# A change to a kernel

A Trainium2 kernel in Tile. Each change is traced through the code before it is run; then its result is given, and at the end why.

## The inputs

From the reference program:

~~~python
D_MODEL = 1024
BATCH = 1
SEQ = 2048
DEPTH = 1
N_MIXERS = 3
HEAD_DIM = 64
N_HEADS = D_MODEL // HEAD_DIM
REL_BUCKETS = 32
REL_MAX_DIST = 2048
Q_BLOCK = 128
LN_EPS = 1e-5
GLA_HEADS = 4
GLA_DK = D_MODEL // 2 // GLA_HEADS
GLA_DV = D_MODEL // GLA_HEADS
GLA_GATE_RANK = 16
GLA_TAU = 16.0
GLA_CHUNK = 64
GLA_IN = 2 * GLA_HEADS * GLA_DK + 2 * GLA_HEADS * GLA_DV + GLA_GATE_RANK
NSA_KV_GROUPS = 4
NSA_Q_PER_KV = N_HEADS // NSA_KV_GROUPS
CMP_LEN = 32
CMP_STRIDE = 16
CMP_HIDDEN = 256
SEL_LEN = 64
SEL_TOP = 16
WIN_LEN = 512
NSA_IN = N_HEADS * HEAD_DIM + 6 * NSA_KV_GROUPS * HEAD_DIM + 3 * N_HEADS
DIL_GROUPS = ((128, 1), (512, 4), (2048, 16))
DIL_IN = len(DIL_GROUPS) * 3 * N_HEADS * HEAD_DIM
D_FF = 2816
CONV_W = 3
DN_ALPHA = (2 * DEPTH) ** 0.25
DN_BETA = (8 * DEPTH) ** -0.25
kernel_name = "hybrid_gla_nsa_dilated_deepnorm"
_drawn_inputs = setup_inputs
def setup_inputs(seed: int = 0) -> dict:
    key = jax.random.key(seed)
    keys = iter(jax.random.split(key, 32))
    def nrm(shape, std):
        return std * jax.random.normal(next(keys), shape, jnp.float32)
    n_a, n_b, n_c = (len(range(m, DEPTH, N_MIXERS)) for m in range(N_MIXERS))
    D = D_MODEL
    hd = N_HEADS * HEAD_DIM
    return {
        'x': nrm((BATCH, SEQ, D), 1.0),
        'c': nrm((BATCH, D), 1.0),
        'rel_table': nrm((REL_BUCKETS, N_HEADS), 0.5),
        'mod_w': nrm((DEPTH, 2, D, 3 * D), 0.5 * D ** -0.5),
        'mod_b': nrm((DEPTH, 2, 3 * D), 0.02),
        'ln_g': 1.0 + nrm((DEPTH, 2, D), 0.02),
        'ln_b': nrm((DEPTH, 2, D), 0.02),
        'gla_w_in': nrm((n_a, D, GLA_IN), D ** -0.5),
        'gla_w_a2': nrm((n_a, GLA_GATE_RANK, GLA_HEADS * GLA_DK), GLA_GATE_RANK ** -0.5),
        'gla_b_a': nrm((n_a, GLA_HEADS * GLA_DK), 0.1),
        'gla_norm_g': 1.0 + nrm((n_a, GLA_DV), 0.02),
        'gla_w_o': nrm((n_a, GLA_HEADS * GLA_DV, D), DN_BETA * (GLA_HEADS * GLA_DV) ** -0.5),
        'nsa_w_in': nrm((n_b, D, NSA_IN), D ** -0.5),
        'nsa_cmp_pe': nrm((n_b, 2, CMP_LEN, HEAD_DIM), 0.1),
        'nsa_cmp_w1': nrm((n_b, 2, CMP_LEN * HEAD_DIM, CMP_HIDDEN), (CMP_LEN * HEAD_DIM) ** -0.5),
        'nsa_cmp_b1': nrm((n_b, 2, CMP_HIDDEN), 0.02),
        'nsa_cmp_w2': nrm((n_b, 2, CMP_HIDDEN, HEAD_DIM), CMP_HIDDEN ** -0.5),
        'nsa_w_o': nrm((n_b, hd, D), DN_BETA * hd ** -0.5),
        'dil_w_in': nrm((n_c, D, DIL_IN), D ** -0.5),
        'dil_w_o': nrm((n_c, hd, D), DN_BETA * hd ** -0.5),
        'ffn_w_up': nrm((DEPTH, D, 2 * D_FF), D ** -0.5),
        'ffn_conv_w': nrm((DEPTH, CONV_W, D_FF), CONV_W ** -0.5),
        'ffn_conv_b': nrm((DEPTH, D_FF), 0.02),
        'ffn_w_down': nrm((DEPTH, D_FF, D), DN_BETA * D_FF ** -0.5),
    }
def setup_inputs(seed=0):
    import zlib
    import numpy as np
    out = dict(_drawn_inputs(seed))
    spreads = {}
    factors = {'gla_b_a': 3.161, 'gla_norm_g': 21.464, 'ffn_conv_b': 8.0}
    for name, (base, spread) in spreads.items():
        noise = np.random.default_rng([zlib.crc32(name.encode()), seed]).standard_normal(out[name].shape)
        drawn = base * np.exp(spread * noise) if base else spread * noise
        out[name] = __import__('jax').numpy.asarray(drawn.astype(out[name].dtype))
    for name, factor in factors.items():
        out[name] = (out[name] * factor).astype(out[name].dtype)
    return out
~~~

## The kernel

This version passes the check below. Parts that the changes do not touch are left out, as marked.

~~~python
from contextlib import ExitStack
import concourse.bass as bass
import concourse.tile as tile
from concourse import mybir
from concourse.masks import make_identity
from concourse._compat import with_exitstack
F32 = mybir.dt.float32
F32R = mybir.dt.float32r
U32 = mybir.dt.uint32
AF = mybir.ActivationFunctionType
ALU = mybir.AluOpType
PSUM = bass.MemoryType.PSUM
DRAM = bass.MemoryType.DRAM
P = 128
D = 1024
S = 2048
KT = D // P
NH = 4
DV = 256
TB = 512
NTB = S // TB
CH = 64
DFF = 2816
NJ = DFF // P
# ... lines 25 to 31 left out
def kernel_body(
    ctx: ExitStack,
# ... lines 34 to 48 left out
    wup: bass.AP,
    cw: bass.AP,
    cb: bass.AP,
    wdn: bass.AP,
    out: bass.AP,
):
    nc = tc.nc
# ... lines 56 to 65 stand in the diff
        tc.add_manual_dep(later.ins, earlier.ins.name,
                          mybir.DependencyInfo(mybir.DependencyClass.NoSync, mybir.DependencyReason.DATA),
                          reason="issue order")
    def load_later(dst, src):
        order(load(dst, src), stream_loads[-1])
    def psum(tag, bufs=1):
# ... lines 72 to 77 stand in the diff
        if "last" in accs:
            order(nc.scalar.copy(h, src), accs["last"])
        else:
            nc.scalar.copy(h, src)
        return nc.vector.tensor_tensor(l, src if lsrc is None else lsrc, h.bitcast(F32), op=ALU.subtract)
    def mm3(po, a, b, first, last, resumed=False):
        nc.tensor.matmul(po, a[0], b[0], start=first, stop=False, skip_group_check=resumed)
        nc.tensor.matmul(po, a[0], b[1], start=False, stop=False, skip_group_check=resumed)
        nc.tensor.matmul(po, a[1], b[0], start=False, stop=last, skip_group_check=resumed)
# ... lines 87 to 93 left out
    def load_unit():
        raw = raw_tile()
        stream_loads.append(load(raw, stream[len(stream_loads)][0]))
        loaded.append(raw)
    def issue(n):
        while len(issued) < min(n, len(stream)):
            if not loaded:
                load_unit()
            raw = loaded.pop(0)
# ... lines 103 to 109 stand in the diff
        n = taken[0]
        taken[0] += 1
        issue(n + 1 + ahead[0])
        return issued[n]
    c_sb = const.tile([P, KT], F32, name="c_sb")
    load(c_sb, cT)
    mbs_sb = const.tile([P, 2, KT, 2], F32, name="mbs_sb")
    load(mbs_sb, mbs)
    cs = const.tile([P, KT], F32, name="cs")
    nc.scalar.activation(cs, c_sb, AF.Silu)
# ... lines 120 to 137 left out
    ba_sb = const.tile([P, NH], F32, name="ba_sb")
    ng_sb = const.tile([P, 2], F32, name="ng_sb")
    cw_sb = const.tile([P, NJ, 3], F32, name="cw_sb")
    cb_sb = const.tile([P, NJ], F32, name="cb_sb")
    halo = const.tile([P, NJ, 2], F32, name="halo")
    A2 = const.tile([P, KT], F32, name="A2")
    B2 = const.tile([P, KT], F32, name="B2")
# ... lines 145 to 150 stand in the diff
        raws = []
        for hf in range(2):
            raws.append(raw_tile("mraw"))
            load(raws[-1], mws[s, kt, hf])
        return raws
    def mod_cols(s, kts, raws=None, pool=True, after=None):
        raws = raws or [mod_load(s, kt) for kt in kts]
        for kt in kts:
            accs[s, kt] = t2p.tile([P, 2, 256], F32, tag="t2", name="macc")
        early, late = (3, 7) if after is None else (1, 3)
        for dk in range(KT):
            sc = cs[:, dk:dk + 1]
            for kt, raw in zip(kts, raws):
                acc = accs[s, kt]
                wk = raw[dk // 4].rearrange("p (k c) -> p k c", k=4)[:, dk % 4]
                if dk == 0:
                    i0 = nc.vector.tensor_scalar(acc[:, 0], wk, sc, None, op0=ALU.mult)
                    if after is not None:
                        order(i0, after)
                elif pool and dk == early:
                    nc.gpsimd.tensor_scalar(acc[:, 1], wk, sc, None, op0=ALU.mult)
                elif pool and dk == late:
                    tmp = smp.tile([P, 256], F32, tag="mtmp", name="mtmp", bufs=1)
                    nc.gpsimd.tensor_scalar(tmp, wk, sc, None, op0=ALU.mult)
                    nc.gpsimd.tensor_tensor(acc[:, 1], acc[:, 1], tmp, op=ALU.add)
                else:
                    accs["last"] = nc.vector.scalar_tensor_tensor(acc[:, 0], wk, sc, acc[:, 0],
                                                                  op0=ALU.mult, op1=ALU.add)
        for kt in kts:
            acc = accs[s, kt]
            if pool:
                (nc.gpsimd if after is None else nc.vector).tensor_tensor(acc[:, 1], acc[:, 0], acc[:, 1], op=ALU.add)
            accs[s, kt] = acc[:, 1 if pool else 0]
    def mod_fin(s, kt):
        acc = accs.pop((s, kt))
        pm = psum("w", 4)
# ... lines 187 to 189 left out
    def gate_step(s, dk, gs):
        if dk == 0:
            gs["acc"] = actp.tile([P, D], F32, tag="act", name="gacc")
        acc = gs["acc"]
        raw = raw_tile("graw")
        load(raw, mwg[s, dk])
        if dk == 0:
            nc.vector.tensor_scalar(acc, raw, cs[:, 0:1], None, op0=ALU.mult)
        else:
            nc.vector.scalar_tensor_tensor(acc, raw, cs[:, dk:dk + 1], acc, op0=ALU.mult, op1=ALU.add)
    def gate_end(s, G, gs):
        load(G, mbg[s:s + 1].partition_broadcast(P))
        for hf in range(2):
            pm = psum("w", 4)
# ... lines 204 to 209 stand in the diff
        steps.setdefault(u, []).append((fn, a))
    def tick():
        u = pos[0]
        pos[0] += 1
        for fn, a in steps.pop(u, []):
# ... lines 215 to 221 stand in the diff
            for pr in range(4):
                raw = raw_tile("xraw")
                load(raw, xT[tb, pr])
                for k in range(2):
                    kt = 2 * pr + k
                    r = raw[:, k * 512:k * 512 + 512]
                    nc.vector.tensor_scalar(r, r, md[:, 0, kt, 1:2], md[:, 0, kt, 0:1], op0=ALU.mult, op1=ALU.add)
                    t = act_tile("xm")
                    split(t[:, 0], t[:, 1], r)
                    xm.append(t)
            return xm
        G1 = ab.tile([P, D], F32, name="G1")
        def fold_G1(half):
            def f(raw):
                rv = raw.rearrange("p (k c) -> p k c", k=2)
                g = G1[:, None, half * 512:half * 512 + 512].to_broadcast([P, 2, 512])
                nc.gpsimd.tensor_tensor(rv, rv, g, op=ALU.mult)
            return f
        start = {}
        def start_loads(pr):
            w = [[actp.tile([P, 1024], F32, tag="act", name="mraw") for hf in range(2)] for i in range(2)]
# ... lines 243 to 249 stand in the diff
            stream.append((wab[n], None if n < 24 else fold_G1((n - 24) // 4)))
        start_loads(0)
        war = t2p.tile([P, KT, 16], F32, tag="t2", name="war")
        load(war, wa)
        for n in range(3):
            load_unit()
# ... lines 256 to 258 left out
        load(ba_sb, ba)
        load(ng_sb, ng)
        waw = ab.tile([P, KT, 96], F32R, name="waw")
        for r in range(3):
            order(nc.scalar.copy(waw[:, :, r * 32:r * 32 + 16], war), acc_last)
            nc.vector.tensor_tensor(waw[:, :, r * 32 + 16:r * 32 + 32], war,
                                    waw[:, :, r * 32:r * 32 + 16].bitcast(F32), op=ALU.subtract)
        w2s = ab.tile([96, 512], F32R, name="w2s")
        def make_w2s():
            w2r = t2p.tile([96, 512], F32, tag="t2", name="w2r")
            load(w2r, wa2)
            order(nc.scalar.copy(w2s, w2r), accs["last"])
            nc.vector.tensor_tensor(w2s[64:96], w2r[64:96], w2s[64:96].bitcast(F32), op=ALU.subtract)
# ... lines 272 to 283 left out
        for tb in range(1, NTB):
# ... lines 285 to 297 left out
                az = t2p.tile([P, TB], F32, tag="t2", name="az")
# ... lines 299 to 301 left out
                mn = t2p.tile([P, TB], F32, tag="t2", name="mn")
# ... lines 303 to 323 left out
            A3 = t2p.tile([96, TB], F32R, tag="t2", name="A3")
# ... lines 325 to 327 left out
        def gemm_a(xm):
            pa = psum("w", 4)
            mm_a(pa, xm, range(KT))
            return evac_a(pa)
        def gemm_start():
            banks = [psum("mm", 4) for _ in range(4)]
            pq, pk, pa = psum("w", 4), psum("w", 4), psum("w", 4)
# ... lines 335 to 394 left out
        def gemm_v(xm, tick):
# ... lines 396 to 401 left out
            tick()
            return v
        def gemm_f(xm):
            w = unit()
            wv = w.rearrange("p s (k c) -> p s k c", k=KT)
            po = psum("mm", 4)
            for kt in range(KT):
                mm3(po, (wv[:, 0, kt], wv[:, 1, kt]), (xm[kt][:, 0], xm[kt][:, 1]), kt == 0, kt == KT - 1)
            return po
        def gemm_q(xm, E, tick, pq=None):
            E1, E2, el = E
            pq = gemm_f(xm) if pq is None else pq
# ... lines 414 to 416 left out
            nc.vector.scalar_tensor_tensor(Q32[:, :, 0:64], qv[:, :, 0], QSCALE, ev[:, :, 0], op0=ALU.mult, op1=ALU.mult)
            nc.vector.scalar_tensor_tensor(Q32[:, :, 128:192], qv[:, :, 1], QSCALE, ev[:, :, 1], op0=ALU.mult, op1=ALU.mult)
            nc.vector.tensor_tensor(Q32[:, :, 64:128], Q32[:, :, 128:192],
                                    el[:, 0, :, None].to_broadcast([P, 4, 64]), op=ALU.mult)
            Q = ab.tile([P, 2, 4, 192], F32R, tag="Q", name="Q", bufs=2)
            split(Q[:, 0], Q[:, 1], Q32)
            tick()
            return Q
        def gemm_k(xm, E, tick, pk=None):
            E1, E2, el = E
# ... lines 427 to 433 stand in the diff
                nc.gpsimd.tensor_tensor(kk[:, :, c], kk[:, :, c],
                                        el[:, 1 + c, :, None].to_broadcast([P, 4, CH]), op=ALU.mult)
            tick()
            return KI, KI32
        def gemm_r(xm, tick):
            pr = gemm_f(xm)
            t = ab.tile([P, TB], F32, tag="sr", name="sr", bufs=4)
            a = nc.scalar.activation(t, pr, AF.Silu)
            order(a, exp_done[-1])
            silu_done.append(a)
            tick()
            return t
        def head_a(H):
# ... lines 447 to 453 stand in the diff
            H["at"] = []
            for g in range(2):
                pa = psum("w", 4)
                pav = pa[:, 0:384].rearrange("p (s c) -> p s c", s=2)
                for i in range(2):
                    s = 2 * g + i
                    tk = slice(s * P, s * P + P)
                    mm3(pav[:, i], (KI[:, 0, tk], KI[:, 1, tk]), (Q[:, 0, s], Q[:, 1, s]), True, True)
# ... lines 462 to 465 left out
                at = ab.tile([P, 2, 2, P], F32R, tag="at", name="at", bufs=2)
                split(at[:, 0], at[:, 1], am)
                H["at"].append(at)
        def head_b(H):
            h, v, KTt, el = H["h"], H["v"], H["KT"], H["el"]
            vs = slice((h % 2) * DV, (h % 2) * DV + DV)
            H["S"] = []
            for g in range(2):
                pst = psum("w", 4)
                for i in range(2):
                    s = 2 * g + i
                    H["S"].append(Shl[h])
                    if H["last"] and s == 3:
                        continue
                    tk = slice(s * P, s * P + P)
                    po = pst[:, i * DV:i * DV + DV]
                    mm3(po, (KTt[:, 0, tk], KTt[:, 1, tk]), (v[s][:, 0, vs], v[s][:, 1, vs]), True, True)
                for i in range(2):
# ... lines 484 to 486 left out
                    po = pst[:, i * DV:i * DV + DV]
                    if H["S"][s] is None:
                        nc.vector.tensor_copy(S32[:, h], po)
                    else:
                        nc.vector.scalar_tensor_tensor(S32[:, h], S32[:, h], el[:, 1, s:s + 1], po,
                                                       op0=ALU.mult, op1=ALU.add)
                    st1 = ab.tile([P, 2, DV], F32R, tag="Shl", name="Shl", bufs=8)
                    split(st1[:, 0], st1[:, 1], S32[:, h])
                    Shl[h] = st1
                    if i == 0:
                        H["S"][-1] = st1
# ... lines 498 to 504 stand in the diff
                at = H["at"][g]
                for i in range(2):
                    s = 2 * g + i
                    pos = po[:, i * DV:i * DV + DV]
                    st = H["S"][s]
                    mm3(pos, (at[:, 0, i], at[:, 1, i]), (v[s][:, 0, vs], v[s][:, 1, vs]), True, st is None)
                    if st is not None:
                        mm3(pos, (Q[:, 0, s, 0:128], Q[:, 1, s, 0:128]), (st[:, 0], st[:, 1]), False, True)
                sq = t2p.tile([P, DV], F32, tag="t2", name="sq")
                for i in range(2):
                    s = 2 * g + i
                    nc.scalar.activation(sq, po[:, i * DV:i * DV + DV], AF.Square, scale=1.0 / 16.0,
                                         accum_out=ss[:, s:s + 1])
                gs = slice(2 * g, 2 * g + 2)
                rsqrt_eps(ss[:, gs], ss[:, gs])
                for i in range(2):
                    s = 2 * g + i
                    nc.scalar.activation(on[:, s], po[:, i * DV:i * DV + DV], AF.Copy, scale=ss[:, s:s + 1])
            H["on"] = on
        def head_d(H):
            on = H["on"]
            for e in range(2):
                pt = psum("w", 4)
                for s in range(4):
                    nc.tensor.transpose(pt[:, s * P:s * P + P], on[:, s, e * P:e * P + P], ident)
                sr = H["sr"][e]
                nc.vector.scalar_tensor_tensor(sr, pt, ng_sb[:, e:e + 1], sr, op0=ALU.mult, op1=ALU.mult)
                gt = act_tile("gated")
                split(gt[:, 0], gt[:, 1], sr)
                H["gated"].append(gt)
# ... lines 535 to 541 stand in the diff
        def out_proj(tb, half, gated, zs, tick):
            cs_ = slice(half * 512, half * 512 + 512)
            banks = [psum("mm", 4) for _ in range(4)]
            for u in range(4):
                w = unit()
                wv = w.rearrange("p s (k c) -> p s k c", k=2)
                for t in range(4):
                    tk = slice(t * P, t * P + P)
# ... lines 550 to 553 left out
                if u < 3:
                    tick()
            for t in range(4):
                nc.vector.scalar_tensor_tensor(zs[t][:, cs_], zs[t][:, cs_], ALPHA, banks[t],
                                               op0=ALU.mult, op1=ALU.add)
                if half == 1:
                    normalise(zs[t])
                    store(zn_d[tb * 4 + t], zs[t])
            tick()
        def ln1_out(tb, zs, kts):
            for kt in kts:
                pt = psum("w", 4)
                for t in range(4):
                    nc.tensor.transpose(pt[:, t * P:t * P + P], zs[t][:, kt * P:kt * P + P], ident)
                xt = t2p.tile([P, TB], F32, tag="t2", name="xt")
                nc.vector.tensor_scalar(xt, pt, A2[:, kt:kt + 1], B2[:, kt:kt + 1], op0=ALU.mult, op1=ALU.add)
                store(xm2_d[tb][kt // 2][:, kt % 2], xt)
        def normalise(z):
            st = smp.tile([P, 2, 6], F32, tag="bst", name="bst")
# ... lines 573 to 588 left out
        def gate2():
            G2t = actp.tile([P, D], F32, tag="act", name="G2t")
            gate_end(1, G2t, gs2)
            store(G2_d, G2t)
            load(cw_sb, cw)
            load(cb_sb, cb)
        for tb in range(NTB):
            last = tb + 1 == NTB
            b = 32 * tb
            gated = []
            Hs = [dict(h=h, last=last, gated=gated) for h in range(NH)]
            for i, u in ((0, 6), (1, 8), (2, 18), (3, 20)):
                at_unit(b + u, head_a, Hs[i])
                at_unit(b + u + 1, head_b, Hs[i])
            for i, u in ((0, 8), (1, 10), (2, 20), (3, 22)):
                at_unit(b + u, head_c, Hs[i])
            for i, u in ((0, 10), (1, 12), (2, 22), (3, 24)):
                at_unit(b + u, head_d, Hs[i])
            if tb == 0:
                load(lnc, lncol)
                for k in range(8):
                    at_unit(5 + k, gate_step, 0, k, gs1)
                at_unit(13, gate_end, 0, G1, gs1)
                for kt in range(KT):
                    at_unit(13 + kt, mod_cols, 1, (kt,))
                    at_unit(14 + kt, mod_fin, 1, kt)
                at_unit(23, mod2)
            if tb == 1:
# ... lines 617 to 622 stand in the diff
                at_unit(b + 29, next_decays)
            pqk = {}
            if tb == 0:
                xm, A3, v0, pqk["pq"], pqk["pk"] = gemm_start()
                nxt["E"] = decays(A3)
            else:
                v0 = gemm_v(xm, tick)
            E = nxt["E"]
            for pr in range(2):
                v = v0 if pr == 0 else gemm_v(xm, tick)
                for h in (2 * pr, 2 * pr + 1):
                    H = Hs[h]
                    H["v"], H["el"] = v, E[h][2]
                    H["Q"] = gemm_q(xm, E[h], tick, pqk.pop("pq", None))
                    H["KI"], H["KK"] = gemm_k(xm, E[h], tick, pqk.pop("pk", None))
                for h in (2 * pr, 2 * pr + 1):
                    Hs[h]["sr"] = []
                    for e in range(2):
                        Hs[h]["sr"].append(gemm_r(xm, tick))
            zs = load_z(tb)
            if not last:
                at_unit(b + 32 + 2, ln1_out, tb, zs, range(0, 4))
                at_unit(b + 32 + 3, ln1_out, tb, zs, range(4, 8))
# ... lines 646 to 652 stand in the diff
        n = len(w)
        for k in range(n):
# ... lines 655 to 784 stand in the diff
            o = hc_d[hf]
            if j % 2 == 0:
                store(o[0][:, m], h0)
                held.append((h0, h1))
                return
            a11, a21 = held.pop()
# ... lines 791 to 847 stand in the diff
    def row(i, alpha=False):
        r = dn.tile([P, D], F32, name=f"row{i}")
        load(r, lnrow[i:i + 1].partition_broadcast(P))
# ... lines 851 to 857 stand in the diff
    def d_load():
        p, i, g = groups[len(dloaded)]
        n = min(2, NP - g)
# ... lines 861 to 867 stand in the diff
    def d_split():
# ... lines 869 to 875 stand in the diff
    def d_get(q):
        while len(dloaded) < min(q + 4, len(groups)):
            d_load()
        while len(dready) < min(q + 3, len(groups)):
            d_split()
        return dready[q]
    def init_acc(p, b, t):
# ... lines 883 to 889 stand in the diff
        nc.gpsimd.tensor_tensor(sm[:, 2:3], sm[:, 0:1], sm[:, 1:2], op=ALU.add)
        nc.gpsimd.tensor_scalar(sm[:, 2:3], sm[:, 2:3], -1.0 / D, None, op0=ALU.mult)
        sq = dn.tile([P, D], F32, tag="y", name="sq", bufs=3)
        y = dn.tile([P, D], F32, tag="y", name="y", bufs=3)
        nc.scalar.activation(sq, a, AF.Square, bias=sm[:, 2:3], accum_out=sm[:, 3:4])
        nc.vector.scalar_tensor_tensor(y, a, sm[:, 2:3], rows[2], op0=ALU.add, op1=ALU.mult)
        nc.gpsimd.tensor_scalar(sm[:, 3:4], sm[:, 3:4], 1.0 / D, EPS, op0=ALU.mult, op1=ALU.add)
        nc.gpsimd.tensor_tensor(sm[:, 3:4], sm[:, 3:4], mhalf[:, 0:1], op=ALU.pow)
        for half in range(2):
            cs_ = slice(half * 512, half * 512 + 512)
            nc.vector.scalar_tensor_tensor(y[:, cs_], y[:, cs_], sm[:, 3:4], rows[3][:, cs_],
                                           op0=ALU.mult, op1=ALU.add)
            store(outr[p * 8 + b * 4 + t][:, cs_], y[:, cs_])
# ... lines 903 to 908 stand in the diff
        for b in range(2):
            for t in range(4):
                acc[b, t] = init_acc(p, b, t)
        for i in ORDER:
            kind, b, half, whole = INTO[i]
            cs_ = slice(half * 512, half * 512 + 512)
# ... lines 915 to 917 left out
            def mms(t, gi, got):
                n = min(2, NP - 2 * gi)
                h, w = got
# ... lines 921 to 925 left out
            def evict(t):
                a, sm = acc[b, t]
                acc_out = {"accum_out": sm[:, half:half + 1]} if whole else {}
                nc.vector.scalar_tensor_tensor(a[:, cs_], bank[kind][t], 1.0, a[:, cs_],
                                               op0=ALU.mult, op1=ALU.add, **acc_out)
# ... lines 931 to 934 left out
            if outer:
                got = [d_get(q + gi) for gi in range(ng)]
# ... lines 937 to 940 left out
            else:
                for gi in range(ng):
                    got = d_get(q + gi)
# ... lines 944 to 948 left out
def _layout(i):
# ... lines 950 to 958 left out
    for pr in range(2):
# ... lines 960 to 963 left out
    for hf in range(2):
        units += pairs(wo[:, hf * 512:hf * 512 + 512])
    wu = f(i["ffn_w_up"])[0]
# ... lines 967 to 971 left out
    return dict(
# ... lines 973 to 981 left out
        wdn=f(i["ffn_w_down"])[0].reshape(NJ, P, D),
    )
def kernel(**inputs):
# ... lines 985 to 991 left out
    for name, a in _layout(inputs).items():
        a = _np.ascontiguousarray(a)
        arrays[f"in_{name}_dram"] = a
        args.append(nc.dram_tensor(f"in_{name}_dram", a.shape, _mybir.dt.from_np(a.dtype), kind="ExternalInput").ap())
    args.append(nc.dram_tensor("out_0_dram", (S, D), _mybir.dt.float32, kind="ExternalOutput").ap())
# ... lines 997 to 1000 left out
~~~

## The check

Each version is built for the chip and then run in the instruction-level simulator with its race detector on. The run must end, and the outputs must be finite and agree with the reference within bounds. A version can fail by a data race, a semaphore race, a deadlock, NaN or inf, wrong values, a read of memory that it has not written, or a refusal by the build. The simulator fills memory that was never written with NaN and refuses most reads of bytes that still belong to an earlier tile. Tile gives a tile its slot at its first write; tiles of one tag take their slots in the order in which the code first writes them, while other ready work may be reordered; a deadlock over slots is found when the kernel is built.

## Change 1, to the kernel above

~~~diff
--- before.py
+++ after.py
@@ -56,10 +56,11 @@
     load = nc.sync.dma_start
     store = nc.sync.dma_start
     const = ctx.enter_context(tc.tile_pool(name="const", bufs=1))
+    smp = ctx.enter_context(tc.tile_pool(name="smp", bufs=6))
     rawp = ctx.enter_context(tc.tile_pool(name="rawp", bufs=4))
     hlp = ctx.enter_context(tc.tile_pool(name="hlp", bufs=4))
     t2p = ctx.enter_context(tc.tile_pool(name="t2p", bufs=5))
-    smp = ctx.enter_context(tc.tile_pool(name="smp", bufs=6))
+    zp = ctx.enter_context(tc.tile_pool(name="zp", bufs=4))
     ps = ctx.enter_context(tc.tile_pool(name="ps", bufs=1, space=PSUM))
     dram = ctx.enter_context(tc.tile_pool(name="dram", bufs=1, space=DRAM))
     def order(later, earlier):
@@ -72,6 +73,14 @@
         return ps.tile([P, 512], F32, tag=tag, name="ps_" + tag, bufs=bufs)
     def raw_tile(name="raw"):
         return rawp.tile([P, 1024], F32, tag="raw", name=name)
+    def z_tile(name="z"):
+        return zp.tile([P, 1024], F32, tag="z", name=name)
+    turn = [0]
+    def hl_tile(tag=None):
+        if tag is None:
+            tag = ("h0", "h1", "h2", "h2")[turn[0] % 4]
+            turn[0] += 1
+        return hlp.tile([P, 2, 1024], F32R, tag=tag, name="hl", bufs=2 if tag == "h2" else 1)
     def act_tile(name):
         return actp.tile([P, 2, 512], F32R, tag="act", name=name)
     def split(h, l, src, lsrc=None):
@@ -103,7 +112,7 @@
             fold = stream[len(issued)][1]
             if fold is not None:
                 fold(raw)
-            hl = hlp.tile([P, 2, 1024], F32R, tag="hl", name="hl")
+            hl = hl_tile()
             split(hl[:, 0], hl[:, 1], raw)
             issued.append(hl)
     def unit():
@@ -145,6 +154,9 @@
     zn_d = [dram.tile([P, D], F32, name=f"zn_d{i}") for i in range(S // P)]
     hc_d = [[dram.tile([P, NP, 512], F32, name=f"hc_d{h}_{i}") for i in range(7)] for h in range(2)]
     wc_d = [dram.tile([P, NP, 512], F32, name=f"wc_d{i}") for i in range(7)]
+    wh_d = [dram.tile([P, 2, 1024], F32, name=f"wh_d{j}") for j in range(NJ)]
+    ws_d = [dram.tile([P, 2, 512], F32, name=f"ws_d{j}") for j in range(NJ)]
+    xt_d = [[[dram.tile([P, 1024], F32, name=f"xt_d{h}_{i}_{r}") for r in range(2)] for i in range(7)] for h in range(2)]
     xm2_d = [[dram.tile([P, 2, TB], F32, name=f"xm2_d{t}_{k}") for k in range(4)] for t in range(NTB)]
     G2_d = dram.tile([P, D], F32, name="G2_d")
     def mod_load(s, kt):
@@ -204,6 +216,23 @@
             sl = slice(hf * 512, hf * 512 + 512)
             nc.tensor.matmul(pm, ones, gs["acc"][:, sl], start=True, stop=True)
             nc.vector.scalar_tensor_tensor(G[:, sl], pm, 1.0, G[:, sl], op0=ALU.add, op1=ALU.add)
+    X_AT = ((0, 0), (1, 0), (1, 1), (0, 1))
+    def x_raw(hf, n, pr, r):
+        half, b = X_AT[n]
+        load(r, xm2_d[2 * hf + b][2 * half + pr].rearrange("p k t -> p (k t)"))
+    def x_pre(hf, pr):
+        b11, b21, b22, b12 = [z_tile("xp") for _ in range(4)]
+        for n, r in ((0, b11), (3, b12), (2, b22), (1, b21)):
+            x_raw(hf, n, pr, r)
+        sub = lambda o, a, b: nc.vector.tensor_tensor(o, a, b, op=ALU.subtract)
+        sub(b11, b12, b11)
+        store(xt_d[hf][4][pr], b11)
+        sub(b12, b22, b12)
+        store(xt_d[hf][6][pr], b12)
+        sub(b22, b22, b11)
+        store(xt_d[hf][5][pr], b22)
+        sub(b21, b21, b22)
+        store(xt_d[hf][3][pr], b21)
     steps = {}
     pos = [0]
     def at_unit(u, fn, *a):
@@ -215,7 +244,7 @@
             fn(*a)
     with ExitStack() as actx:
         ab = actx.enter_context(tc.tile_pool(name="ab", bufs=1, reuse_waits="tile"))
-        actp = actx.enter_context(tc.tile_pool(name="actp", bufs=20, reuse_waits="tile"))
+        actp = actx.enter_context(tc.tile_pool(name="actp", bufs=16, reuse_waits="tile"))
         xrow = x.rearrange("(t p) d -> t p d", p=P)
         def make_xm(tb):
             xm = []
@@ -243,7 +272,7 @@
             for hf in range(2):
                 for i in range(2):
                     load(w[i][hf], mws[0, 2 * pr + i, hf])
-            xr = actp.tile([P, 1024], F32, tag="act", name="xraw")
+            xr = z_tile("xraw")
             load(xr, xT[0, pr])
             start[pr] = w + [xr]
         for n in (4, 5, 0, 1, 2, 3, *range(6, 32)):
@@ -427,7 +456,7 @@
             pk = gemm_f(xm) if pk is None else pk
             KI32 = t2p.tile([P, TB], F32, tag="t2", name="KI32")
             nc.vector.tensor_tensor(KI32, pk, E2, op=ALU.mult)
-            KI = act_tile("KI")
+            KI = zp.tile([P, 2, 512], F32R, tag="z", name="KI")
             split(KI[:, 0], KI[:, 1], KI32)
             kk = KI32.rearrange("p (s c t) -> p s c t", s=4, c=2)
             for c in range(2):
@@ -447,7 +476,7 @@
             pt = psum("w", 4)
             for s in range(4):
                 nc.tensor.transpose(pt[:, s * P:s * P + P], H["KK"][:, s * P:s * P + P], ident)
-            KTt = act_tile("KTt")
+            KTt = zp.tile([P, 2, 512], F32R, tag="z", name="KTt")
             split(KTt[:, 0], KTt[:, 1], pt)
             H["KT"] = KTt
             KI, Q = H["KI"], H["Q"]
@@ -498,7 +527,7 @@
         def head_c(H):
             h, v, Q = H["h"], H["v"], H["Q"]
             vs = slice((h % 2) * DV, (h % 2) * DV + DV)
-            on = actp.tile([P, 4, DV], F32, tag="act", name="on")
+            on = zp.tile([P, 4, DV], F32, tag="z", name="on")
             ss = smp.tile([P, 4], F32, tag="ss", name="ss")
             for g in range(2):
                 po = psum("w", 4)
@@ -535,7 +564,7 @@
         def load_z(tb):
             zs = []
             for t in range(4):
-                z = actp.tile([P, D], F32, tag="act", name="z")
+                z = z_tile()
                 load(z, xrow[tb * 4 + t])
                 zs.append(z)
             return zs
@@ -617,6 +646,9 @@
                 for k in range(8):
                     at_unit(b + 4 + k, gate_step, 1, k, gs2)
                 at_unit(b + 12, gate2)
+            if tb == 2:
+                at_unit(b + 4, x_pre, 0, 0)
+                at_unit(b + 13, x_pre, 0, 1)
             if not last:
                 at_unit(b + 25, next_xm, tb + 1)
                 at_unit(b + 28, next_a)
@@ -646,7 +678,7 @@
             out_proj(tb, 0, gated, zs, tick)
             out_proj(tb, 1, gated, zs, tick)
             if last:
-                ln1_out(tb, zs, range(0, 8))
+                zs_last = zs
             else:
                 xm = nxt["xm"]
     def mmk(po, w, x, first):
@@ -655,130 +687,94 @@
             mm3(po, w[k], x[k], first and k == 0, k == n - 1, not first)
     def add(eng, o, a, b, op=ALU.add):
         return eng.tensor_tensor(o, a, b, op=op)
-    def hl_tile():
-        return hlp.tile([P, 2, 1024], F32R, tag="hl", name="hl")
     SUB = ALU.subtract
     with ExitStack() as uctx:
         up = uctx.enter_context(tc.tile_pool(name="up", bufs=1, reuse_waits="tile"))
-        def x_sums(hf):
-            X = [[None, None] for _ in range(7)]
-            def put(i, pr, src):
+        PROD = (0, 1, 5, 6, 4, 3, 2)
+        lo, hi = slice(0, 512), slice(512, 1024)
+        def x_stage(hf, i):
+            raws = []
+            for pr in range(2):
+                r = z_tile("xs") if hf == 1 or (len(staged) > 5 and len(staged) % 2) else raw_tile("xs")
+                staged.append(r)
+                if i < 3:
+                    x_raw(hf, i, pr, r)
+                else:
+                    load(r, xt_d[hf][i][pr])
+                raws.append(r)
+            return raws
+        staged = []
+        def x_fill(X, i, raws):
+            X[i] = []
+            for pr in range(2):
                 t = up.tile([P, 2, 1024], F32R, tag="x", name="xc", bufs=14)
-                split(t[:, 0], t[:, 1], src)
-                X[i][pr] = t
-            raws = [{}, {}]
-            for n, (what, pr) in enumerate((w, pr) for w in ((0, 0), (1, 0), (1, 1), (0, 1)) for pr in range(2)):
-                half, b = what
-                r = raw_tile("x2raw") if n in (1, 3, 5, 6) else up.tile([P, 1024], F32, tag="raw2", name="x2raw", bufs=3)
-                load(r, xm2_d[2 * hf + b][2 * half + pr].rearrange("p k t -> p (k t)"))
-                raws[pr][what] = r
-                if what[1] == 0:
-                    put(half, pr, r)
-                elif half == 1:
-                    put(2, pr, r)
-            for pr in range(2):
-                b11, b21, b22, b12 = (raws[pr][w] for w in ((0, 0), (1, 0), (1, 1), (0, 1)))
-                add(nc.vector, b11, b12, b11, SUB)
-                put(4, pr, b11)
-                add(nc.gpsimd, b12, b22, b12, SUB)
-                add(nc.vector, b22, b22, b11, SUB)
-                put(5, pr, b22)
-                add(nc.gpsimd, b21, b21, b22, SUB)
-            for pr in range(2):
-                put(6, pr, raws[pr][0, 1])
-                put(3, pr, raws[pr][1, 0])
-            def of(i):
-                return [(X[i][k // 2][:, 0, k % 2 * 512:k % 2 * 512 + 512],
-                         X[i][k // 2][:, 1, k % 2 * 512:k % 2 * 512 + 512]) for k in range(4)]
-            return [of(i) for i in range(7)]
-        G2 = up.tile([P, D], F32, name="G2")
-        load(G2, G2_d)
-        def w_load(j):
+                split(t[:, 0], t[:, 1], raws[pr])
+                for k in range(2):
+                    X[i].append((t[:, 0, k * 512:k * 512 + 512], t[:, 1, k * 512:k * 512 + 512]))
+        def w_load(hf, j):
             wu, wg = raw_tile("wu"), raw_tile("wg")
             load(wu, wup[2 * j])
             load(wg, wup[2 * j + 1])
-            return dict(wu=wu, wg=wg)
-        lo, hi = slice(0, 512), slice(512, 1024)
-        def w_a(W):
-            W["h0"] = hl_tile()
+            return dict(hf=hf, j=j, wu=wu, wg=wg)
+        def w_sums1(W):
+            if W["hf"] == 0:
+                W["s3"] = up.tile([P, 512], F32, tag="s3", name="s3")
+                add(nc.vector, W["s3"], W["wu"][:, lo], W["wg"][:, lo], SUB)
+            add(nc.vector, W["wg"][:, lo], W["wg"][:, lo], W["wg"][:, hi])
+        def w_h0(W):
+            W["h0"] = hl_tile("h0")
             split(W["h0"][:, 0], W["h0"][:, 1], W["wu"])
-            W["s3"] = up.tile([P, 512], F32, tag="s3", name="s3", bufs=2)
-            add(nc.gpsimd, W["s3"], W["wu"][:, lo], W["wg"][:, lo], SUB)
-        def w_b(W):
-            add(nc.gpsimd, W["wg"][:, lo], W["wg"][:, lo], W["wg"][:, hi])
-            W["h1"] = hl_tile()
+        def w_sums2(W):
+            if W["hf"] == 0:
+                add(nc.vector, W["wu"][:, lo], W["wg"][:, lo], W["wu"][:, lo], SUB)
+                add(nc.vector, W["wu"][:, hi], W["wu"][:, hi], W["wu"][:, lo], SUB)
+        def w_h2(W):
+            W["h2"] = hl_tile("h2")
+            if W["hf"] == 0:
+                split(W["h2"][:, 0], W["h2"][:, 1], W["wu"])
+                store(wh_d[W["j"]], W["h2"].bitcast(F32))
+            else:
+                load(W["h2"].bitcast(F32), wh_d[W["j"]])
+        def w_h3(W):
+            W["h3"] = up.tile([P, 2, 512], F32R, tag="h3", name="h3")
+            if W["hf"] == 0:
+                split(W["h3"][:, 0], W["h3"][:, 1], W["s3"])
+                store(ws_d[W["j"]], W["h3"].bitcast(F32))
+            else:
+                load(W["h3"].bitcast(F32), ws_d[W["j"]])
+        def w_h1(W):
+            W["h1"] = hl_tile("h1")
             split(W["h1"][:, 0], W["h1"][:, 1], W["wg"])
-        def w_c(W):
-            add(nc.gpsimd, W["wu"][:, lo], W["wg"][:, lo], W["wu"][:, lo], SUB)
-            add(nc.gpsimd, W["wu"][:, hi], W["wu"][:, hi], W["wu"][:, lo], SUB)
-            W["h2"] = hl_tile()
-            split(W["h2"][:, 0], W["h2"][:, 1], W["wu"])
-        def w_d(W):
-            W["h3"] = up.tile([P, 2, 512], F32R, tag="h3", name="h3", bufs=2)
-            split(W["h3"][:, 0], W["h3"][:, 1], W["s3"])
         WHERE = (("h0", 0), ("h0", 1), ("h2", 1), ("h1", 1), ("h1", 0), ("h2", 0), ("h3", 0))
-        def prod(W, X, i, po, first):
+        def prod(st, i, po, first):
             h, half = WHERE[i]
-            w = [(W[h][:, 0, half * 512 + k * P:half * 512 + k * P + P],
-                  W[h][:, 1, half * 512 + k * P:half * 512 + k * P + P]) for k in range(4)]
-            mmk(po, w, X[i], first)
+            t = st["W"][h]
+            w = [(t[:, 0, half * 512 + k * P:half * 512 + k * P + P],
+                  t[:, 1, half * 512 + k * P:half * 512 + k * P + P]) for k in range(4)]
+            mmk(po, w, st["X"][i], first)
+            if st["refill"] is not None:
+                x_fill(st["refill"], i, ahead_x.pop(0))
+                if len(nextx) > 0:
+                    ahead_x.append(x_stage(1, nextx.pop(0)))
         def keep(po, name):
             t = t2p.tile([P, 512], F32, tag="t2", name=name)
-            nc.scalar.copy(t, po)
-            return t
+            return t, nc.scalar.copy(t, po)
         def hid_tile(name):
-            return up.tile([P, 512], F32, tag="hid", name=name, bufs=6)
-        def conv(U, b, j):
+            return up.tile([P, 512], F32, tag="hid", name=name, bufs=5)
+        def conv_a(U, b, j):
             ct = hid_tile("ct")
             o = 512 * b
-            nc.vector.tensor_scalar(ct, U[:, o + 2:o + 514], cw_sb[:, j, 2:3], cb_sb[:, j:j + 1],
-                                    op0=ALU.mult, op1=ALU.add)
+            nc.scalar.activation(ct, U[:, o + 2:o + 514], AF.Identity, bias=cb_sb[:, j:j + 1], scale=cw_sb[:, j, 2:3])
+            return ct
+        def conv_b(ct, U, b, j):
+            o = 512 * b
             for i in (1, 0):
                 nc.vector.scalar_tensor_tensor(ct, U[:, o + i:o + i + 512], cw_sb[:, j, i:i + 1], ct,
                                                op0=ALU.mult, op1=ALU.add)
-            nc.scalar.activation(ct, ct, AF.Silu)
-            return ct
-        def first_part(hf, j, W, X, prev):
-            st = dict(j=j, hf=hf, W=W, X=X)
-            pa = psum("mm", 4)
-            st["pa"] = pa
-            prod(W, X, 0, pa, True)
-            p1 = keep(pa, "p1")
-            if prev is not None:
-                last_part(prev)
-            pb = psum("mm", 4)
-            prod(W, X, 1, pb, True)
-            U = up.tile([P, 1026], F32, tag="U", name="U")
-            st["U"] = U
-            if hf == 0:
-                nc.gpsimd.memset(U[:, 0:2], 0.0)
-            else:
-                nc.gpsimd.tensor_copy(U[:, 0:2], halo[:, j])
-            add(nc.vector, U[:, 2:514], pb, p1)
-            st["h0"] = conv(U, 0, j)
-            return st
-        def mid_part(st):
-            W, X, pa = st["W"], st["X"], st["pa"]
-            pc = psum("w", 4)
-            st["pc"] = pc
-            prod(W, X, 4, pc, True)
-            prod(W, X, 5, pa, False)
-            st["u2"] = keep(pa, "u2")
-            prod(W, X, 6, pa, False)
-            u3 = keep(pa, "u3")
-            add(nc.vector, u3, pc, u3)
-            st["g1"] = u3
-        def last_part(st):
-            W, X, pa, pc, U, j = st["W"], st["X"], st["pa"], st["pc"], st["U"], st["j"]
-            prod(W, X, 3, pa, False)
-            add(nc.vector, st["h0"], st["h0"], pa, ALU.mult)
-            prod(W, X, 2, pc, False)
-            add(nc.vector, U[:, 514:1026], pc, st["u2"])
-            if st["hf"] == 0:
-                nc.gpsimd.tensor_copy(halo[:, j], U[:, 1024:1026])
-            h1 = conv(U, 1, j)
-            add(nc.vector, h1, h1, st["g1"], ALU.mult)
-            hid_out(st["hf"], j, st["h0"], h1)
+        def silu(ct, after):
+            a = nc.scalar.activation(ct, ct, AF.Silu)
+            if after is not None:
+                order(a, after)
         held = []
         def hid_out(hf, j, h0, h1):
             m = j // 2
@@ -791,57 +787,137 @@
             a12, a22 = h0, h1
             store(o[1][:, m], a12)
             store(o[3][:, m], a22)
-            s3 = hid_tile("hs3")
-            add(nc.gpsimd, s3, a11, a21, SUB)
-            store(o[6][:, m], s3)
-            add(nc.gpsimd, a21, a21, a22)
+            add(nc.vector, a11, a11, a21, SUB)
+            store(o[6][:, m], a11)
+            add(nc.vector, a21, a21, a22)
             store(o[4][:, m], a21)
-            add(nc.gpsimd, a11, a21, a11, SUB)
-            store(o[5][:, m], a11)
-            add(nc.gpsimd, a12, a12, a11, SUB)
-            store(o[2][:, m], a12)
+            late.append((o, m, a11, a12, a22))
+        late = []
+        def hid_late():
+            if late:
+                o, m, a11, a12, a22 = late.pop()
+                add(nc.vector, a22, a22, a11, SUB)
+                store(o[5][:, m], a22)
+                add(nc.vector, a12, a12, a22, SUB)
+                store(o[2][:, m], a12)
+        wd = []
+        def down_fold(m):
+            for n in range(2):
+                r = z_tile("wd")
+                load(r, wdn[2 * m + n])
+                wd.append(r)
+            for r in wd:
+                add(nc.vector, r, r, G2, ALU.mult)
         def down_sums(m):
-            ra, rb = [up.tile([P, 1024], F32, tag="raw2", name="wd", bufs=3) for _ in range(2)]
-            for n, r in ((0, ra), (1, rb)):
-                load(r, wdn[2 * m + n])
-                add(nc.gpsimd, r, r, G2, ALU.mult)
+            ra, rb = wd
+            wd.clear()
             store(wc_d[0][:, m], ra[:, lo])
             store(wc_d[1][:, m], rb[:, lo])
             store(wc_d[2][:, m], rb[:, hi])
-            t3 = hid_tile("wt3")
-            add(nc.gpsimd, t3, rb[:, hi], ra[:, hi], SUB)
+            t3 = t2p.tile([P, 512], F32, tag="t2", name="wt3")
+            add(nc.vector, t3, rb[:, hi], ra[:, hi], SUB)
             store(wc_d[6][:, m], t3)
-            add(nc.gpsimd, ra[:, hi], ra[:, hi], ra[:, lo], SUB)
+            add(nc.vector, ra[:, hi], ra[:, hi], ra[:, lo], SUB)
             store(wc_d[4][:, m], ra[:, hi])
-            add(nc.gpsimd, ra[:, lo], rb[:, hi], ra[:, hi], SUB)
+            add(nc.vector, ra[:, lo], rb[:, hi], ra[:, hi], SUB)
             store(wc_d[5][:, m], ra[:, lo])
-            add(nc.gpsimd, rb[:, lo], rb[:, lo], ra[:, lo], SUB)
+            add(nc.vector, rb[:, lo], rb[:, lo], ra[:, lo], SUB)
             store(wc_d[3][:, m], rb[:, lo])
-        Wn = w_load(0)
-        for f in (w_a, w_b, w_c, w_d):
-            f(Wn)
+        def prev_gate(p):
+            prod(p, 3, p["pa"], False)
+            add(nc.vector, p["h0"], p["h0"], p["pa"], ALU.mult)
+        def prev_up(p):
+            prod(p, 2, p["pc"], False)
+            add(nc.vector, p["U"][:, 514:1026], p["pc"], p["u2"])
+            if p["hf"] == 0:
+                nc.gpsimd.tensor_copy(halo[:, p["j"]], p["U"][:, 1024:1026])
+            p["h1"] = conv_a(p["U"], 1, p["j"])
+        def prev_end(p, after):
+            silu(p["h1"], after)
+            add(nc.vector, p["h1"], p["h1"], p["g1"], ALU.mult)
+            hid_out(p["hf"], p["j"], p["h0"], p["h1"])
+        X0 = [None] * 7
+        XN = [None] * 7
+        first_x = list(PROD)
+        got = [x_stage(0, first_x.pop(0))]
+        W = w_load(0, 0)
+        w_sums1(W)
+        w_h0(W)
+        x_fill(X0, 0, got.pop(0))
+        w_sums2(W)
+        w_h2(W)
+        for i in PROD[1:]:
+            x_fill(X0, i, x_stage(0, i))
+            if i == 5:
+                w_h3(W)
+            if i == 1:
+                ln1_out(NTB - 1, zs_last, range(8))
+        nextx, ahead_x = list(PROD), []
+        todo = {6: [(x_pre, 1, 0)], 9: [(x_pre, 1, 1)]}
+        G2 = up.tile([P, D], F32, name="G2")
+        load(G2, G2_d)
         prev = None
-        for hf in range(2):
-            X = x_sums(hf)
-            for j in range(NJ):
-                W = Wn
-                more = hf == 0 or j + 1 < NJ
-                if more:
-                    Wn = w_load((j + 1) % NJ)
-                n = hf * NJ + j
-                if n % 4 == 1:
-                    down_sums(n // 4)
-                st = first_part(hf, j, W, X, prev)
-                if more:
-                    w_a(Wn)
-                    w_b(Wn)
-                mid_part(st)
-                if more:
-                    w_c(Wn)
-                    w_d(Wn)
-                prev = st
-                tick()
-        last_part(prev)
+        for n in range(2 * NJ):
+            hf, j = divmod(n, NJ)
+            Wn = w_load((n + 1) // NJ, (n + 1) % NJ) if n + 1 < 2 * NJ else None
+            if n == NJ - 2:
+                for _ in range(2):
+                    ahead_x.append(x_stage(1, nextx.pop(0)))
+            st = dict(j=j, hf=hf, W=W, X=X0 if hf == 0 else XN, refill=XN if n == NJ - 1 else None)
+            pa = st["pa"] = psum("mm", 4)
+            prod(st, 0, pa, True)
+            p1, _ = keep(pa, "p1")
+            if hf == 1 and j % 2 == 1:
+                down_fold(j // 2)
+            if Wn is not None:
+                w_sums1(Wn)
+            if prev is not None:
+                prev_gate(prev)
+            w_h1(W)
+            pb = psum("mm", 4)
+            prod(st, 1, pb, True)
+            U = st["U"] = up.tile([P, 1088], F32, tag="U", name="U", bufs=2)
+            if hf == 0:
+                nc.gpsimd.memset(U[:, 0:2], 0.0)
+            else:
+                nc.gpsimd.tensor_copy(U[:, 0:2], halo[:, j])
+            add(nc.vector, U[:, 2:514], pb, p1)
+            st["h0"] = conv_a(U, 0, j)
+            if Wn is not None:
+                w_h0(Wn)
+            conv_b(st["h0"], U, 0, j)
+            prod(st, 5, pa, False)
+            st["u2"], u2i = keep(pa, "u2")
+            silu(st["h0"], u2i)
+            if Wn is not None:
+                w_sums2(Wn)
+            if prev is not None:
+                prev_up(prev)
+            if Wn is not None:
+                w_h2(Wn)
+            if prev is not None:
+                conv_b(prev["h1"], prev["U"], 1, prev["j"])
+            prod(st, 6, pa, False)
+            u3, u3i = keep(pa, "u3")
+            if prev is not None:
+                prev_end(prev, u3i)
+            pc = st["pc"] = psum("w", 4)
+            prod(st, 4, pc, True)
+            add(nc.vector, u3, pc, u3)
+            st["g1"] = u3
+            if Wn is not None:
+                w_h3(Wn)
+            if hf == 1 and j % 2 == 1:
+                down_sums(j // 2)
+            hid_late()
+            for f, *a in todo.pop(n, ()):
+                f(*a)
+            prev, W = st, Wn
+        prev_gate(prev)
+        prev_up(prev)
+        conv_b(prev["h1"], prev["U"], 1, prev["j"])
+        prev_end(prev, None)
+        hid_late()
     dn = ctx.enter_context(tc.tile_pool(name="dn", bufs=1, reuse_waits="tile"))
     outr = out.rearrange("(t p) d -> t p d", p=P)
     ORDER = (0, 1, 4, 5, 6, 3, 2)
@@ -851,7 +927,6 @@
         if alpha:
             nc.vector.tensor_scalar(r, r, ALPHA, None, op0=ALU.mult)
         return r
-    rows = [row(i, i < 2) for i in range(4)]
     groups = [(p, i, g) for p in range(2) for i in ORDER for g in range(0, NP, 2)]
     flip = [0]
     dloaded, dready = [], []
@@ -861,7 +936,7 @@
         got = []
         for d in (hc_d[p][i], wc_d[i]):
             flip[0] += 1
-            r = raw_tile() if flip[0] % 2 else dn.tile([P, 1024], F32, tag="draw", name="draw", bufs=4)
+            r = raw_tile() if flip[0] % 2 else z_tile("draw")
             load(r[:, 0:n * 512], d[:, g:g + n].rearrange("p a c -> p (a c)"))
             got.append(r)
         dloaded.append((n, got))
@@ -869,7 +944,7 @@
         n, raws = dloaded[len(dready)]
         got = []
         for k, r in enumerate(raws):
-            use = hl_tile() if len(dready) % 3 == 0 else dn.tile([P, 2, 1024], F32R, tag="dhl", name="dhl", bufs=8)
+            use = hl_tile() if len(dready) % 3 == 2 and len(dready) > 2 else dn.tile([P, 2, 1024], F32R, tag="dhl", name="dhl", bufs=8)
             split(use[:, 0, 0:n * 512], use[:, 1, 0:n * 512], r[:, 0:n * 512])
             got.append(use)
         dready.append(got)
@@ -883,7 +958,7 @@
         a = dn.tile([P, D], F32, tag="acc", name="acc", bufs=10)
         load(a, zn_d[p * 8 + b * 4 + t])
         nc.vector.tensor_tensor(a, a, rows[0], op=ALU.mult)
-        nc.gpsimd.tensor_tensor(a, a, rows[1], op=ALU.add)
+        nc.vector.tensor_tensor(a, a, rows[1], op=ALU.add)
         sm = smp.tile([P, 4], F32, tag="lsm", name="lsm", bufs=12)
         return a, sm
     def ln2(p, b, t, a, sm):
@@ -903,6 +978,8 @@
     INTO = {0: ("A", 0, 0, False), 1: ("C", 0, 0, True), 4: ("C", 1, 1, False), 5: ("A", 0, 1, False),
             6: ("A", 1, 1, True), 3: ("A", 1, 0, True), 2: ("C", 0, 1, True)}
     q = 0
+    d_get(0)
+    rows = [row(i, i < 2) for i in range(4)]
     for p in range(2):
         bank = {"A": [None] * 4, "C": [None] * 4}
         acc = {}
~~~

### Trace

1. The diff, hunk by hunk.
 - Pools: `smp` moves up; `zp` (4 bufs, tag "z", 4 KiB each) is new.
 - `z_tile`, `hl_tile`: the "hl" ring of 4 becomes "h0" (1), "h1" (1), "h2" (2).
 - `issue` calls `hl_tile()`.
 - DRAM tiles `wh_d`, `ws_d`, `xt_d` are new.
 - `x_raw`, `x_pre`: input sums made early through "z".
 - `actp` goes from 20 to 16; `xr`, `KI`, `KTt`, `on` and `z` move to "z".
 - `x_pre` at units 4 and 13 of `tb == 2`; the last `ln1_out` is deferred.
 - The FFN-up loop is rewritten: staging, weight sums, product order, convolution, hidden and down sums.
 - FFN-down: `draw` becomes `z_tile`, `hl_tile` is used on other groups, `rows` come later, one add goes to VectorE.

2. Space. In the first phase `actp` loses 4×4096 and `zp` adds 4×4096; `hlp` stays 8+8+16 = 32 KiB. In `up`, the old bytes were 14×8192 + 3×4096 + 4096 + 2×2048 + 2×4096 + 6×2048 + 4104 = 159752. The new ones are 114688 + 4096 + 2048 + 4096 + 10240 + 2×4352 = 143872, plus `zp` 16384 = 160256. That is 504 bytes more before padding. In `dn`, `draw` loses 16 KiB and `zp` adds it. `const` and much of `ab` are left out, so no total can be formed; growth is small.

3. Can "z" lock up in the first phase? A block has 32 units: `gemm_v` 0-3, q0 4, k0 5, q1 6, k1 7, r 8-11, and likewise 12-23, then `out_proj` 24-31. The previous four `zs` are read last by `ln1_out` at units 2 and 3, before `KI` of head 0 at 5. Unit 6 brings `KTt` and finishes `KI`; unit 7 brings KI1 and `head_b`; unit 8 KTt1 and `on`; unit 10 the second `on`. At most three or four are live, each freed by work that needs no later "z" tile. `load_z` comes after unit 23 while `on` of head 3 waits for `head_d` at 24. The fourth z load waits for that transpose, which needs only `on`, `ident` and PSUM "w". No cycle.

4. `x_pre(0, pr)` in `tb == 2` takes four "z" tiles at b+4 and b+13. At b+4 `ln1_out(1)` (b+2, b+3) is done with its `zs`, and KI0 comes at 5. At b+13 both `on` tiles ended by 12. It reads `xm2_d[0]` and `xm2_d[1]`, both written by then. Closed.

5. Are 16 "act" slots enough? `gated` (8) with the next `xm` (8) is 16; the current `xm` ends at unit 23 and `next_xm` starts at 25. `gacc` and `G2t` in block 1 meet 8 xm and 4 gated: 14. Each start load drops from five "act" tiles to four, with the fifth in "z".

6. Do fixed tags hurt `issue`? Unit n+4 now needs exactly unit n's slot where its tag is "h0" or "h1". In `gemm_start` (mostly left out) the q and k units may outlive the next two. The waiting split then delays its own matmuls; the q matmuls depend on `xm` and their own bank, so they can go ahead as ready work. No cycle is visible.

7. Input sums. Old: X4 = b12−b11, X6 = b22−b12, X5 = b22−X4, X3 = b21−X5. `x_pre` does `sub(b11, b12, b11)`, `sub(b12, b22, b12)`, `sub(b22, b22, b11)`, `sub(b21, b21, b22)` and stores to 4, 6, 5, 3. `X_AT` indices 0, 3, 2, 1 give b11, b12, b22, b21. Equal.

8. Start of FFN-up. `zs_last` fills all four "z" slots. With `hf == 0`, `x_stage` takes a "z" tile only if `len(staged) > 5` and it is odd: first at count 7, product 6. `ln1_out` is emitted after product 1, so those slots are released. Raw slots: two for X0, two for W, then two more pairs. `wg` stays live until `w_h1`; if a staging load had to wait for its slot, `w_h1` needs only `wg` and the "h1" slot, not X, so it is ready. No cycle.

9. Weight tiles. "h0" is used by products 0 and 1; `w_h0(Wn)` follows `prod(st, 1, ...)`. "h1" is used by 4 and 3; `w_h1(W)` follows `prev_gate(prev)`. "h2" is used by 5 and 2 with two slots; `w_h2(Wn)` follows `prev_up(prev)`. "h3" is used by 6; `w_h3(Wn)` comes after. `s3` is read by `w_h3` in the iteration before the next `w_sums1`. For `hf == 1`, `wh_d[j]` and `ws_d[j]` were stored 22 iterations earlier. `wg` sums are made in both halves, the `wu` sums only in the first, where h2 is made from them. Closed.

10. Are the DMA operands legal? `W["h2"].bitcast(F32)` against an F32 DRAM tile keeps one dtype on both sides, so no cast. The Trainium skill's DMA page says a cast needs the GpSimd queue and that a float32r destination always casts; the bitcast avoids it. The bits are those the split rounded. Whether the builder objects to a float32r matmul on bytes a DMA wrote as F32 is not shown.

11. PSUM. `pa`: product 0 starts, `p1` copied, 5 added, `u2` copied, 6 added, `u3` copied, then 3 in the next iteration. `pc`: 4 starts, read into g1, then 2 next iteration. `pb` has its own tile. Each live "mm" or "w" tile has its own bank, so no start clears another group's bits (the Trainium skill's PSUM page: a start clears a whole bank). Sums equal the old ones. Live at once: two `pa`, one `pb`, two `pc`; four slots each.

12. Refill. At n = 20 stages 0 and 1 take four "z" tiles. At n = 21 product 0 fills XN[0] from the first pair, then stages 5; products 1, 5, 6, 4 follow, and 3 and 2 run at n = 22. X0 is last read in the same order `PROD`, so the 14 "x" slots come free in that order. XN[3] and XN[2] are first used at n = 23. Products 3 and 2 of n = 20 read X0[3] and X0[2] during n = 21, before their refill. `x_pre(1, ...)` at n = 6 and 9 precedes the stage, after `ln1_out` of block 3. `down_fold` first runs at n = 23. Closed.

13. Convolution. `conv_a` is Identity with a per-partition scale and bias: the same as multiply-add. `U` has two slots for st and prev. `halo[:, j]` is written 21 iterations before its read. `silu` orders against `u2i` and `u3i`, both already emitted on ScalarE.

14. Hidden sums. a11 becomes A11−A21 (o6); a21 becomes A21+A22 (o4); `hid_late` gives a22−a11 = A22+A21−A11 (o5), and a12 minus that (o2). The old values are identical, and `o[3]` is stored before a22 changes. "hid" at an odd predecessor: a11, a21, h0 and h1 of prev, h0 of st: exactly five. "t2" needs at most about four.

15. Down sums run for `hf == 1` and odd j, m = 0..10, all eleven. The formulas are unchanged; `wt3` moves to "t2".

16. FFN-down. Groups 0-4 now all use "dhl" (8 slots, four groups). In the non-outer path group 4's split waits for group 0's matmuls: fine. An `outer` product holds six groups; from q a multiple of 6 above 0, groups q+2 and q+5 are on hl, so 8 + 4 fits. Only `outer` at q = 0 would ask for five "dhl" groups; the line defining `outer` is left out. `rows` are written before `init_acc`.

17. No fault follows from the printed lines. The riskiest access is the refill of "x" during n = 21, closed by the matching `PROD` order. What remains is the unseen `outer`, the float32r load, and space. Forecast: it should pass.

Verdict before the run: it passes the check (chance of passing: 73 in 100).

### Result

The version passed the check. It also gave the right result on a Trainium2 chip.

## Why change 1 passed

A near version deadlocked:

~~~text
DeadlockException: Deadlock detected!
Tile hs3_8328 (needed by I-8329, InstTensorTensor from kernel.py::689) is waiting for a slot of tag 'hid' of pool 'up' (bufs=5); all of that tag's slots are held by ct_8015, ct_8129, ct_8167, ct_8264, ct_8302.
Tile U_8541 (needed by I-8542, InstMemset from kernel.py::877) is waiting for a slot of tag 'U' (without tag= or offset=, a tile's tag is its name) of pool 'up' (bufs=2); all of that tag's slots are held by U_8261, U_8406.
Tile hl_8691 (needed by I-8692, InstTensorCopy from kernel.py::88) is waiting for a slot of tag 'h0' of pool 'hlp' (bufs=1); all of that tag's slots are held by hl_8546.
[cut]
~~~

From that version to this one:

~~~diff
--- before.py
+++ after.py
@@ -788,13 +788,17 @@
             store(o[1][:, m], a12)
             store(o[3][:, m], a22)
-            s3 = hid_tile("hs3")
-            add(nc.vector, s3, a11, a21, SUB)
-            store(o[6][:, m], s3)
+            add(nc.vector, a11, a11, a21, SUB)
+            store(o[6][:, m], a11)
             add(nc.vector, a21, a21, a22)
             store(o[4][:, m], a21)
-            add(nc.vector, a11, a21, a11, SUB)
-            store(o[5][:, m], a11)
-            add(nc.vector, a12, a12, a11, SUB)
-            store(o[2][:, m], a12)
+            late.append((o, m, a11, a12, a22))
+        late = []
+        def hid_late():
+            if late:
+                o, m, a11, a12, a22 = late.pop()
+                add(nc.vector, a22, a22, a11, SUB)
+                store(o[5][:, m], a22)
+                add(nc.vector, a12, a12, a22, SUB)
+                store(o[2][:, m], a12)
         wd = []
         def down_fold(m):
@@ -811,5 +815,5 @@
             store(wc_d[1][:, m], rb[:, lo])
             store(wc_d[2][:, m], rb[:, hi])
-            t3 = hid_tile("wt3")
+            t3 = t2p.tile([P, 512], F32, tag="t2", name="wt3")
             add(nc.vector, t3, rb[:, hi], ra[:, hi], SUB)
             store(wc_d[6][:, m], t3)
@@ -906,4 +910,5 @@
             if hf == 1 and j % 2 == 1:
                 down_sums(j // 2)
+            hid_late()
             for f, *a in todo.pop(n, ()):
                 f(*a)
@@ -913,4 +918,5 @@
         conv_b(prev["h1"], prev["U"], 1, prev["j"])
         prev_end(prev, None)
+        hid_late()
     dn = ctx.enter_context(tc.tile_pool(name="dn", bufs=1, reuse_waits="tile"))
     outr = out.rearrange("(t p) d -> t p d", p=P)
~~~

The place that decides is tag `hid`, cut from six slots to `bufs=5`. When the previous column has an odd `j`, `hid_out` finds five tiles live: `a11, a21 = held.pop()`, `a12, a22 = h0, h1`, and the current column's `st["h0"]`, already made by `conv_a(U, 0, j)`. No slot is left.

The passing version asks for none. `add(nc.vector, a11, a11, a21, SUB)` writes the first difference over `a11`. `hid_late` then builds the other two sums over `a22` and `a12`, after `store(o[3][:, m], a22)` and `store(o[1][:, m], a12)` are issued; the sums are the same in exact arithmetic, though their fp32 rounding may differ. `hid_late()` runs in the same iteration, so four slots come free before the next `conv_a`.

The near version wrote `s3 = hid_tile("hs3")`. Its message says `hs3_8328` waits for `hid` while `ct_8015, ct_8129, ct_8167, ct_8264, ct_8302` hold all five. By creation order these are likely the even column's h0, the odd column's h0, the even column's h1, the current h0 and the odd column's h1.

Four of them are freed only after sums that stand behind the `hs3` subtraction, and the fifth in a later iteration. The `U` and `h0` waits are likely consequences. The deciding rule, that a tag shares `bufs` slots and a tile waits while all are held, comes from the message and the code's `bufs=5`.

The trace in hindsight. The forecast was right. Step 14 decided it: it counted `a11`, `a21`, the previous column's h0 and h1, and the current h0 as "exactly five", and checked the in-place sums. Step 17 called the "x" refill riskiest; the near run shows `hid` had no spare slot.

Two details are inexact, and neither changes the forecast. Step 11 counts two `pc` tiles live at once, but in code order `prev_up(prev)` reads the previous one before `pc = st["pc"] = psum("w", 4)` makes the next, so one is live. Step 14 calls the old values identical, but A22−(A11−A21) and (A21+A22)−A11 agree only in exact arithmetic and may round differently.

The pass settles step 2's unformed space total, step 10's doubt about a float32r matmul on loaded bytes, and step 16's `outer` at q = 0. Step 6 rested on left-out parts of `gemm_start`, and step 16 on the left-out definition of `outer`.

To carry over. When a change cuts a tag's `bufs` while tiles are held across loop iterations, count the tiles live at the busiest point, the next column's included, and check that no scratch tile of that tag is first written there.
